# A change to a kernel

A Trainium2 kernel in raw Bass. Each change is traced through the code before it is run; then its result is given, and at the end why.

## The inputs

From the reference program:

~~~python
D_MODEL = 1024
BATCH = 1
SEQ = 256
DEPTH = 1
PLE_DIM = 256
EPS = 1e-6
ROPE_THETA = 10000.0
MOBA_HEADS = 8
MOBA_HEAD_DIM = 64
MOBA_BLOCK = 256
MOBA_TOPK = 3
MOBA_Q_CHUNK = 16
MOBA_WIDTH = MOBA_HEADS * MOBA_HEAD_DIM
MLA_HEADS = 8
MLA_Q_LORA = 256
MLA_KV_LORA = 128
MLA_NOPE_DIM = 64
MLA_ROPE_DIM = 32
MLA_V_DIM = 64
MLA_QK_DIM = MLA_NOPE_DIM + MLA_ROPE_DIM
MLA_WIDTH = MLA_HEADS * MLA_V_DIM
MLA_Q_BLOCK = 128
N_EXPERTS = 32
TOP_K = 4
D_EXPERT = 1024
SWIGLU_LIMIT = 7.0
SWIGLU_ALPHA = 1.702
EXPERT_ROW_BLOCK = 128
IN_SPLITS = (MOBA_WIDTH, MOBA_WIDTH, MOBA_WIDTH, MLA_Q_LORA, MLA_KV_LORA, MLA_ROPE_DIM, D_MODEL, D_MODEL)
D_IN = 3 * MOBA_WIDTH + MLA_Q_LORA + MLA_KV_LORA + MLA_ROPE_DIM + 2 * D_MODEL
DEPTH_2 = 2
CONV_WIDTH = D_MODEL // 2
CONV_HEADS = 8
CONV_K = 3
POOL_WIDTH = D_MODEL // 2
POOL_WINDOWS = (2, 4, 8, 16)
POOL_GROUPS = len(POOL_WINDOWS)
POOL_GROUP_DIM = POOL_WIDTH // POOL_GROUPS
MIX_WIDTH = CONV_WIDTH + POOL_WIDTH
def setup_inputs(seed=0):
    out = dict(first_inputs(seed))
    for name, value in second_inputs(seed + 1).items():
        if name != "x":
            out[name + "_2"] = value
    return out
def setup_inputs(seed=0):
    import zlib
    import numpy as np
    out = dict(_drawn_inputs(seed))
    spreads = {}
    factors = {'moba_q_norm': 3.107,
     'moba_k_norm': 3.696,
     'mla_q_lat_norm': 6.933,
     'mla_kv_lat_norm': 4.156,
     'mla_q_norm': 2.918,
     'mla_k_norm': 4.051,
     'b_gate_up': 7.992,
     'b_down': 8.0,
     'g_ple': 39.664,
     'b_ada_2': 3.136,
     'g_post_2': 4.135}
    for name, (base, spread) in spreads.items():
        noise = np.random.default_rng([zlib.crc32(name.encode()), seed]).standard_normal(out[name].shape)
        drawn = base * np.exp(spread * noise) if base else spread * noise
        out[name] = __import__('jax').numpy.asarray(drawn.astype(out[name].dtype))
    for name, factor in factors.items():
        out[name] = (out[name] * factor).astype(out[name].dtype)
    return out
~~~

## The kernel

This version passes the check below. Parts that the changes do not touch are left out, as marked.

~~~python
import numpy as np
import concourse.bass as bass
from concourse import mybir
from contextlib import ExitStack
P = 128
S, D = 256, 1024
HALVES = S // P
KC = D // P
HEADS, HD = 8, 64
QL, KVL, ROPE, QK = 256, 128, 32, 96
NOPE, VD = 64, 64
E, TOPK, F = 32, 4, 1024
CAP = 64
# ... lines 14 to 35 left out
C_ID, C_BEFORE, C_ONES, C_SLOT = 0, P, 2 * P, 3 * P
# ... lines 37 to 51 left out
def shape_constants():
# ... lines 53 to 76 left out
    inv = np.stack([1.0 / np.minimum(np.arange(1, S + 1), w) for w in POOL_WINDOWS]).astype(np.float32)
    return c, np.ascontiguousarray(np.broadcast_to(inv.reshape(1, -1), (P, 4 * S)))
def build(nc, t, out):
# ... lines 80 to 83 left out
    V, G, A, T = nc.vector, nc.gpsimd, nc.scalar, nc.tensor
    ds = bass.ds
    ctx = ExitStack()
    with ctx:
# ... lines 88 to 98 left out
        HN = sb("HN", [P, HALVES, D])
        HT = sb("HT", [P, KC, S])
        const = sb("const", [P, NCONST])
        arena = sb("arena", [P, 72 * 256])
# ... lines 103 to 105 left out
        tok_low = rounded("tok_low", "HN", [P, HALVES, KC, P])
        tok_high = rounded("tok_high", "arena", [P, HALVES, KC, P], 48 * 256)
# ... lines 108 to 110 left out
        HT_r, HN_r = rounded("HT_r", "HT", [P, KC, S]), rounded("HN_r", "HN", [P, KC, S])
        tabs = sb("tabs", [P, 4 * HALVES * HD + 4 * HALVES * ROPE])
        gains = sb("gains", [P, 2 * HD + 2 * QK + E])
# ... lines 114 to 116 left out
        wr = sb("wr", [P, KC, E])
        posm = sb("posm", [P, HALVES, PCOLS + 2])
        gain8 = sb("gain8", [P, KC])
        mix8 = sb("mix8", [P, KC])
        wtok = sb("wtok", [P, HALVES, PCOLS])
        st = sb("st", [P, 128])
        cwide = sb("cwide", [P, KC, 2 * ADA_COLS - 1])
        nextra = sb("nextra", [P, 1], i32)
        top_i = sb("top_i", [P, HALVES, 8], u32)
        ps = ctx.enter_context(nc.psum_tensor("ps", [P, 8, 512], fp32))
        def view(kb, n, pattern=None, **kw):
            a = arena[:, kb * 256:kb * 256 + n]
            return a.rearrange(pattern, **kw) if pattern else a
        ident = const[:, C_ID:C_ID + P]
        before = const[:, C_BEFORE:C_BEFORE + P]
# ... lines 132 to 134 left out
        hn_flat = HN[:].rearrange("p a b -> p (a b)")
        ht_flat = HT[:].rearrange("p a b -> p (a b)")
        ada_rows = [view(24, 512), ht_flat[:, 1024:1536]]
        ada_mods = [view(26, 512, "p (r n) -> p r n", r=4), ht_flat[:, 1536:2048].rearrange("p (r n) -> p r n", r=4)]
        gate = [view(0, HALVES * D, "p (a b) -> p a b", a=HALVES), view(24, HALVES * D, "p (a b) -> p a b", a=HALVES)]
# ... lines 140 to 145 stand in the diff
        qTa = hn_flat[:, 0:D].rearrange("p (a b) -> p a b", a=4)
        kTa = hn_flat[:, D:2 * D].rearrange("p (a b) -> p a b", a=4)
        qm = view(36, HALVES * HEADS * QK, "p (a b) -> p a b", a=HALVES)
        km = view(42, HALVES * HEADS * QK, "p (a b) -> p a b", a=HALVES)
# ... lines 150 to 155 stand in the diff
        lat = view(66, HALVES * 416, "p (a b) -> p a b", a=HALVES)
        prob = view(66, 2 * 384, "p (a b) -> p a b", a=2)
        probT = view(69, 2 * 384, "p (a b) -> p a b", a=2)
        scratch = arena[:, 24 * 256 + 128:26 * 256]
        lg, mask, ex, em, pm = [scratch[:, 64 * i:64 * i + 64].rearrange("p (a b) -> p a b", a=HALVES) for i in range(5)]
        top_v = scratch[:, 320:336].rearrange("p (a b) -> p a b", a=HALVES)
        top_f = scratch[:, 336:352].rearrange("p (a b) -> p a b", a=HALVES)
        xg = view(0, KC * P, "p (a b) -> p a b", a=KC)
        yslot = [view(4 + 2 * i, 512) for i in range(2)]
# ... lines 165 to 171 stand in the diff
                      for i, low in ((2, HT_r), (3, HN_r))]
        W3 = PAD + S
        U = view(32, 4 * W3, "p (a b) -> p a b", a=4)
        WA = arena[:, 36 * 256 + 64:36 * 256 + 64 + 4 * W3].rearrange("p (a b) -> p a b", a=4)
        WB = arena[:, 40 * 256 + 128:40 * 256 + 128 + 4 * W3].rearrange("p (a b) -> p a b", a=4)
        diag, conv = WB[:, :, PAD:W3], WA[:, :, PAD:W3]
        PL, SG, T1, UA = [view(45 + 4 * i, D) for i in range(4)]
        rdiag = [U[:, h, PAD:PAD + P] for h in range(HALVES)]
        Z = arena[:, 61 * 256:61 * 256 + 4 * (S + 2)].rearrange("p (a b) -> p a b", a=4)
        invw = arena[:, 65 * 256 + 32:65 * 256 + 32 + D]
        wpool = arena[:, 69 * 256 + 64:69 * 256 + 64 + 512].rearrange("p (a b) -> p a b", a=4)
        pin = ht_flat[:, 0:HALVES * 256].rearrange("p (a b) -> p a b", a=HALVES)
        pT = tabs[:, 0:2 * S].rearrange("p (a b) -> p a b", a=2)
        YG = view(49, 2 * D, "p (a b) -> p a b", a=HALVES)
        yT3 = hn_flat.rearrange("p (a b) -> p a b", a=KC)
        TM = HALVES * HD
# ... lines 188 to 192 left out
            ltab.append([tabs[:, o + j * LT:o + (j + 1) * LT] for j in range(2)])
            o += 2 * LT
        g_mq, g_mk = gains[:, 0:HD], gains[:, HD:2 * HD]
        g_lq, g_lk = gains[:, 2 * HD:2 * HD + QK], gains[:, 2 * HD + QK:2 * HD + 2 * QK]
        b_rt = gains[:, 2 * HD + 2 * QK:2 * HD + 2 * QK + E]
# ... lines 198 to 204 stand in the diff
        bias_high bias_ready pick_ready pickw_ready esel0_ready esel1_ready xg_ready gather_done gu_used
        g_ready mid_ready sig_ready hid_ready scatT_done scat_ready hidT_full hidT_ready
        y_ready sc_ready sc_used
        pads_set ple_sums ple_sig x_cols x_ready
        l_sums l_rdiag l_pooled l_gp_sig l_ga_sig l_conv l_diag l_yhalf l_ysum l_tmp l_step
# ... lines 210 to 214 left out
        full1, moved1 = [sem(f"full1_{p}") for p in range(4)], [sem(f"moved1_{p}") for p in range(4)]
# ... lines 216 to 218 left out
        def ordinals(uses):
            fills, moves, at = [0] * 4, [0] * 4, {}
            for name, p, chunks in uses:
                at[name] = (p, fills[p], moves[p], chunks)
                moves[p] += 1
                fills[p] += chunks is None
            return at, fills, moves
        N = None
        order1 = [(name, kh) for name in ("q", "k", "lat", "v") for kh in range(2)]
        order1 += [("ada0", i) for i in range(2 * ADA_COLS)]
        order1 += [(name, kh) for name in ("ga0", "ga1", "gb0", "gb1") for kh in range(2)]
# ... lines 230 to 232 left out
        at1 = {c: n for n, c in enumerate(order1)}
        def used1(name):
            return 1 + max(n for c, n in at1.items() if c[0] == name)
        U1, _, _ = ordinals([("hT0", 0, N), ("hT1", 1, N), ("q", 2, used1("q")), ("vec", 1, N), ("k", 0, used1("k")),
                             ("lat", 1, used1("lat")), ("v", 2, used1("v")), ("qTa", 0, N), ("kTa", 1, N),
# ... lines 238 to 244 stand in the diff
        ADA_BANK = 7
        U3, _, _ = ordinals([("pT", 2, N), ("pp0", 0, 1), ("pp1", 2, 1), ("hT0", 1, N), ("hT1", 3, N),
                             ("g0", 1, 3), ("g1", 3, 5)])
        UL, LF, LM = ordinals([("hT0", 0, N), ("hT1", 1, N), ("up", 2, 2), ("gp", 3, 4), ("ua", 0, 6), ("mix", 1, N),
                               ("ca", 2, 8), ("ba", 3, 10), ("ga", 0, 12), ("gpb", 1, N), ("y0", 2, 15), ("y1", 3, 16)])
        def filled(eng, name):
            p, fills, _, chunks = U1[name]
            if chunks:
                eng.wait_ge(s["chunk_used1"], chunks)
            else:
                eng.wait_ge(full1[p], fills + 1)
            return p
        def moved(eng, name):
            eng.wait_ge(moved1[U1[name][0]], U1[name][2] + 1)
            return U1[name][0]
        def free(pe, name):
            if U1[name][2]:
                pe.wait_ge(moved1[U1[name][0]], U1[name][2])
            return U1[name][0]
# ... lines 264 to 287 left out
        def flat(p, n=1024, at=0):
            return ps[:, 2 * p:2 * p + 2, :].rearrange("p a b -> p (a b)")[:, at:at + n]
# ... lines 290 to 296 left out
        w_in_v = t["w_in"][0].rearrange("(p k) n -> p k n", k=KC)
        GROUP1 = ["q", "k", "lat", "v", "ga0", "ga1", "gb0", "gb1"]
# ... lines 299 to 344 left out
        def _(sp):
# ... lines 346 to 365 left out
            for n, (src, a, b) in enumerate(chunks1):
                if n == used1("ada0") + SLOTS1 + 1:
                    ada_moved(0)
                if n >= SLOTS1:
                    sp.wait_ge(s["chunk_used1"], n - SLOTS1 + 1)
# ... lines 371 to 394 left out
            def phase1_left(q):
                of_chunks = [n for n in range(N1) if n % SLOTS1 // 2 == q]
                if of_chunks:
                    sp.wait_ge(s["chunk_used1"], max(of_chunks) + 1)
            sp.wait_ge(s["y_done"], 2)
# ... lines 400 to 419 left out
            for n, (src, a, b) in enumerate(chunks3):
# ... lines 421 to 430 left out
        def _(pool):
# ... lines 432 to 435 left out
            def b2(a, w):
                return a.unsqueeze(1).to_broadcast([P, HALVES, w])
# ... lines 438 to 445 left out
            def power(w0, n):
                powers[0] += 1
                pool.wait_ge(s["pow_in"], powers[0])
                G.tensor_tensor(st[:, w0:w0 + n], st[:, w0:w0 + n],
                                const[:, C_MHALF:C_MHALF + 1].to_broadcast([P, n]),
# ... lines 451 to 453 left out
            for i, g in ((0, g_mq), (1, g_mk)):
                table(mtab[i], const[:, C_MCOS:C_MSIN], const[:, C_MSIN:C_LCOS], g, HD)
            for i, g in ((0, g_lq), (1, g_lk)):
                last = table(ltab[i], const[:, C_LCOS:C_LSIN], const[:, C_LSIN:C_SEL], g[:, NOPE:QK], ROPE)
            last.then_inc(s["tables_done"], 1)
            power(16, 16)
            power(32, 16)
# ... lines 461 to 467 stand in the diff
                    rows = raw_bias[r0:r0 + E, :]
                    pool.dma_start(rows[:, 0:1024].rearrange("p (u n) -> p u n", u=2), gate_up[:, :, g, :]
                                   ).then_inc(s["bias_in"], 16)
                    pool.dma_start(rows[:, 1024:1536], t["b_down"][0, :, g * 512:g * 512 + 512]
                                   ).then_inc(s["bias_in"], 16)
# ... lines 473 to 491 left out
        def _(act):
            act.dma_start(ident, t["consts"][:, 0:P]).then_inc(s["ident_in"], 16)
            act.dma_start(mix8[:], t["g_mix"][0].rearrange("(p k) -> p k", k=KC)).then_inc(s["mix_in"], 16)
            act.dma_start(gain8[:], t["g_ffn"][0].rearrange("(p k) -> p k", k=KC)).then_inc(s["gain_in"], 16)
            act.wait_ge(s["cwide_zero"], 1)
            A.activation(st[:, 126:127], cwide[:, 0, 0:1], ACT.Square)
            def scaled(p, done, dst, n, gain):
                for i in range(n):
                    last = A.activation(dst(i), flat(p, S, i * S), ACT.Copy, scale=gain(i))
                last.then_inc(done[p], 1)
            def move(name, dst, src):
                p = filled(act, name)
                A.copy(dst, src(p)).then_inc(moved1[p], 1)
# ... lines 505 to 510 left out
            scaled(filled(act, "hT0"), moved1, lambda i: HT[:, i, :], 4, lambda i: cols(mix8, i))
            for h in range(HALVES):
                A.activation(HN[:, h, :], X[:, h, :], ACT.Square, accum_out=st[:, 118 + h:119 + h]).then_inc(s["x_sums"], 1)
# ... lines 514 to 516 left out
            A.copy(colA[:], ps[:, 2 * p, 0:NA])
            A.copy(colB[:], ps[:, 2 * p + 1, 0:NB]).then_inc(moved1[p], 1)
            moved(act, "vec")
            A.activation(st[:, 100:108], colB[:, B_C:B_C + KC], ACT.Sigmoid).then_inc(s["c_sigmoid"], 1)
# ... lines 521 to 523 left out
            for name, dst in (("qTa", qTa), ("kTa", kTa)):
                move(name, dst, lambda p: flat(p).rearrange("p (a b) -> p a b", a=4))
            scaled(filled(act, "latT"), moved1, lambda i: latT[i], 3, lambda i: cols(colA, A_LAT + i))
            act.wait_ge(s["pow_out"], 4)
            for h in range(HALVES):
                p = filled(act, f"qm{h}")
                A.activation(qm[:, h, :], flat(p, 768), ACT.Copy, scale=st[:, h:h + 1]).then_inc(moved1[p], 1)
            for h in range(HALVES):
                p = filled(act, f"kv{h}")
                A.activation(kv[:, h, :], flat(p), ACT.Copy, scale=st[:, 2 + h:3 + h]).then_inc(moved1[p], 1)
            def ada_out(l):
# ... lines 535 to 540 stand in the diff
                act.wait_ge(s["scored"], h + 1)
                c = 64 + h // HEADS * 16 + h % HEADS
                A.activation(prob[:, b, 0:P], prob[:, b, 0:P], ACT.Exp, bias=st[:, 48 + 2 * b:49 + 2 * b],
                             scale=scale, accum_out=st[:, c:c + 1])
                A.activation(prob[:, b, P:3 * P], prob[:, b, P:3 * P], ACT.Exp, bias=st[:, 49 + 2 * b:50 + 2 * b],
                             scale=scale, accum_out=st[:, c + 8:c + 9]).then_inc(s["prob_done"], 1)
                if h % 4 == 3:
# ... lines 548 to 559 stand in the diff
                move(f"mT{j}", mT[:, 4 * j:4 * j + 4, :].rearrange("p a b -> p (a b)"), flat)
            act.wait_ge(s["bias_in"], 16 * 8)
            A.copy(bias[:], raw_bias).then_inc(s["bias_high"], 1)
            for h in range(HALVES):
                act.wait_ge(s["x_half"], h + 1)
                A.activation(HN[:, h, :], X[:, h, :], ACT.Square, accum_out=st[:, h:h + 1]).then_inc(s["ffn_sums"], 1)
                p = filled(act, f"fT{h}")
                A.copy(HT[:, 0:4, h * P:h * P + P], flat(p, 512).rearrange("p (a b) -> p a b", a=4)
                       ).then_inc(s["fT_high"], 1)
                act.wait_ge(s["pow_out"], FFN_NORM + h)
                A.activation(tok_high[:, h], X[:, h, :].rearrange("p (q k) -> p k q", k=KC), ACT.Copy,
# ... lines 571 to 576 left out
            with act.Fori(0, extra * PAIRS + PAIRS) as i:
                for e in range(2):
                    act.wait_ge(s["g_ready"], i * 2 + (e + 1))
                    A.activation(sig, glu, ACT.Sigmoid, scale=ALPHA).then_inc(s["sig_ready"], 1)
                    if e == 0:
                        act.wait_ge(s["scatT_done"], i + (1 + FIRST))
                        act.wait_ge(s["sc_ready"], i * 2 + 2)
                        A.copy(scat, ps[:, 4, :].rearrange("p (h v b) -> p h v b", h=HALVES, v=2)
                               ).then_inc(s["scat_ready"], 1)
                    act.wait_ge(s["hidT_full"], i * 2 + (e + 1))
                    A.copy(hidT, ps[:, 4, :]).then_inc(s["hidT_ready"], 1)
                    act.wait_ge(s["chunk_used2"], i * (2 * GROUPS) + (e * GROUPS + GROUPS))
                    for g in range(2):
                        at = 64 * (g ^ e)
                        last = A.copy(yslot[g][at:at + CAP, :], ps[at:at + CAP, 5, :])
                    last.then_inc(s["y_ready"], 1)
            def w_split(m):
# ... lines 594 to 597 left out
                A.copy(high_of(m), slot3(n)).then_inc(s["w_highs"], 1)
            cols_moved = [0]
            def columns(j, ps_of, func, **of):
                for i in (4 * j, 4 * j + 1):
                    last = A.activation(HT[:, i, :], ps_of(i % 4), func, **{a: f(i) for a, f in of.items()})
# ... lines 603 to 605 left out
                A.copy(xT_r[0][:, 4 * j:4 * j + 2, :], HT[:, 4 * j:4 * j + 2, :]).then_inc(s["x_highs"], 1)
# ... lines 607 to 610 left out
            A.copy(pT, flat(p, 512).rearrange("p (a b) -> p a b", a=2)).then_inc(moved3[p], 1)
            for j in range(2):
                p = filled3(act, f"hT{j}")
                columns(j, lambda i: flat(p, S, i * S), ACT.Copy, scale=lambda i: cols(colA, A_PLE + i))
            for h in range(HALVES):
                A.activation(HN[:, h, :], X[:, h, :], ACT.Square, accum_out=st[:, h:h + 1]).then_inc(s["ple_sums"], 1)
# ... lines 617 to 637 left out
            for l in range(LAYERS):
# ... lines 639 to 647 left out
                A.copy(U[:, :, PAD:W3], flat(p).rearrange("p (a b) -> p a b", a=4)).then_inc(movedL[p], 1)
# ... lines 649 to 651 left out
                A.activation(SG, flat(p), ACT.Sigmoid).then_inc(s["l_gp_sig"], 1)
# ... lines 653 to 655 left out
                A.copy(UA, flat(p)).then_inc(movedL[p], 1)
# ... lines 657 to 660 left out
                A.activation(SG, flat(p), ACT.Sigmoid).then_inc(s["l_ga_sig"], 1)
                p = filledL(act, l, "gpb")
                movedL_(act, l, "ca")
                A.copy(UA, flat(p)).then_inc(movedL[p], 1)
# ... lines 665 to 679 left out
        def _(dve):
            steps = [0]
            def run(ins):
                steps[0] += 1
                ins.then_inc(s["dve_step"], 1)
# ... lines 685 to 692 left out
            V.tensor_tensor(HT[:, 4:KC, :], flat(p).rearrange("p (a b) -> p a b", a=4),
                            mix8[:, 4:KC].unsqueeze(2).to_broadcast([P, 4, S]), ALU.mult).then_inc(moved1[p], 1)
# ... lines 695 to 729 left out
            def rope(x, tab, w, done):
# ... lines 731 to 738 left out
                run(V.tensor_tensor(x, x, tb[0].to_broadcast([P, HALVES, HEADS, w]), ALU.mult))
# ... lines 740 to 746 left out
            def moba_ready(i, raw, done):
                moved(dve, raw)
                mean_squares(moba[i], HD, 16 + 16 * i)
                unit_heads(moba[i], HD, 16 + 16 * i)
                rope(four(moba[i], HD), mtab[i], HD, done)
            moba_ready(0, "q", "q_ready")
            moba_ready(1, "k", "k_ready")
            moved(dve, "lat")
            sq = SQ[:, 0:HALVES * 384].rearrange("p (a b) -> p a b", a=HALVES)
            run(V.tensor_tensor(sq, lat[:, :, 0:384], lat[:, :, 0:384], ALU.mult))
            join()
            run(V.tensor_reduce(st[:, 0:2], sq[:, :, 0:QL], AX, ALU.add))
            run(V.tensor_reduce(st[:, 2:4], sq[:, :, QL:384], AX, ALU.add))
            join()
            run(V.tensor_scalar(st[:, 0:2], st[:, 0:2], 1.0 / QL, EPS, ALU.mult, ALU.add))
            V.tensor_scalar(st[:, 2:4], st[:, 2:4], 1.0 / KVL, EPS, ALU.mult, ALU.add).then_inc(s["pow_in"], 1)
            power()
            moved(dve, "kv0")
            moved(dve, "kv1")
            kvh = kv.rearrange("p a (h d) -> p (a h) d", d=NOPE + VD)
            run(V.tensor_copy(km.rearrange("p a (h d) -> p (a h) d", d=QK)[:, :, 0:NOPE], kvh[:, :, 0:NOPE]))
            run(V.tensor_copy(four(km, QK)[:, :, :, NOPE:QK],
                              lat[:, :, 384:416].unsqueeze(2).to_broadcast([P, HALVES, HEADS, ROPE])))
            join()
            def mla_step(i):
                x, tag, g = ((qm, "mlaq_ready", g_lq), (km, "mlak_ready", g_lk))[i // 3]
                if i == 0:
                    moved(dve, "qm0")
                    moved(dve, "qm1")
# ... lines 776 to 779 left out
                else:
                    xs = x.rearrange("p a (h d) -> p (a h) d", d=QK)
                    run(V.tensor_tensor(xs[:, :, 0:NOPE], xs[:, :, 0:NOPE],
                                        g[:, 0:NOPE].unsqueeze(1).to_broadcast([P, 16, NOPE]), ALU.mult))
                    rope(four(x, QK)[:, :, :, NOPE:QK], ltab[i // 3], ROPE, tag)
            def score(h):
                b, scale = h % 2, (HD if h < HEADS else QK) ** -0.5
                bank = 2 * b
                dve.wait_ge(s["s_full"], h + 1)
                if h >= 2:
                    dve.wait_ge(s["t_full"], h - 1)
                run(V.tensor_tensor_reduce(out=prob[:, b, 0:P], in0=ps[:, bank, 0:P], in1=causal[:, 0:P], scale=1.0,
                                           scalar=-3e38, op0=ALU.add, op1=ALU.max,
                                           accum_out=st[:, 48 + 2 * b:49 + 2 * b]))
                V.tensor_tensor_reduce(out=prob[:, b, P:3 * P], in0=ps[:, bank, P:3 * P], in1=causal[:, P:3 * P],
                                       scale=1.0, scalar=-3e38, op0=ALU.add, op1=ALU.max,
                                       accum_out=st[:, 49 + 2 * b:50 + 2 * b]).then_inc(s["s_free"], 1)
                dve.wait_ge(s["s_free"], h + 1)
                join()
                V.tensor_scalar(st[:, 48 + 2 * b:50 + 2 * b], st[:, 48 + 2 * b:50 + 2 * b], -scale, None,
                                ALU.mult).then_inc(s["scored"], 1)
            def out_of_t(h):
                dve.wait_ge(s["t_full"], h + 1)
# ... lines 803 to 816 stand in the diff
                    mod_columns(0, 2 * p, moved1[p], U1["mod0"][2] + 1)
                for h in range(h0, h0 + HEADS + 1):
# ... lines 819 to 828 stand in the diff
                part = slice(g * 512, g * 512 + 512)
                p = filled(dve, f"A{g}")
                V.tensor_tensor(merged[:, :, part], gate[0][:, :, part], pair(p), ALU.mult).then_inc(moved1[p], 1)
                moved(dve, f"A{g}")
                p = filled(dve, f"B{g}")
                V.tensor_tensor(tmp, gate[1][:, :, part], pair(p), ALU.mult).then_inc(moved1[p], 1)
                moved(dve, f"B{g}")
                V.tensor_tensor(merged[:, :, part], merged[:, :, part], tmp, ALU.add).then_inc(s["merged_done"], 1)
                dve.wait_ge(s["merged_done"], g + 1)
            def x_sum(h):
# ... lines 839 to 841 left out
                else:
                    dve.wait_ge(s["chunk_used1"], used1("o1"))
                for g, b in enumerate((p, q)):
                    part = X[:, h, g * 512:g * 512 + 512]
                    ins = V.tensor_tensor(part, part, ps[:, 2 * b + h, :], ALU.add)
# ... lines 847 to 850 left out
                    else:
                        run(ins)
                if h:
                    moved(dve, "o0")
                    moved(dve, "o1")
# ... lines 856 to 859 left out
            def columns_of_x(h):
                p = filled(dve, f"fT{h}")
                V.tensor_copy(HT[:, 4:8, h * P:h * P + P], flat(p, 512, 512).rearrange("p (a b) -> p a b", a=4)
# ... lines 863 to 868 left out
            def low_part(h):
                dve.wait_ge(s["tok_highs"], h + 1)
                V.scalar_tensor_tensor(tok_low[:, h], X[:, h, :].rearrange("p (q k) -> p k q", k=KC), st[:, h:h + 1],
                                       tok_high[:, h].bitcast(fp32), ALU.mult, ALU.subtract).then_inc(s["tok_lows"], 1)
            def choose(h):
                dve.wait_ge(s["rt_full"], h + 1)
                run(V.scalar_tensor_tensor(lg[:, h, :], ps[:, RT_BANK, h * E:h * E + E], st[:, h:h + 1], b_rt,
                                           ALU.mult, ALU.add))
                join()
                run(V.max(top_v[:, h, :], lg[:, h, :]))
                join()
                V.tensor_scalar(st[:, 4 + h:5 + h], top_v[:, h, 0:1], -1.0, None, ALU.mult).then_inc(s["lg_ready"], 1)
                run(V.max_index(top_i[:, h, :], top_v[:, h, :], lg[:, h, :]))
                join()
                run(V.tensor_copy(top_f[:, h, :], top_i[:, h, :]))
                join()
                for j in range(TOPK):
# ... lines 886 to 888 left out
                    else:
                        ins = V.scalar_tensor_tensor(mask[:, h, :], slots[:, 0:E], idx, mask[:, h, :],
# ... lines 891 to 936 left out
            def pick_tokens(c):
                both = [P, HALVES, 2, CAP]
# ... lines 939 to 941 left out
            def gathered():
                V.tensor_tensor(xg, flat(1).rearrange("p (a b) -> p a b", a=KC),
                                gain8[:].unsqueeze(2).to_broadcast([P, KC, P]), ALU.mult).then_inc(s["xg_ready"], 1)
# ... lines 945 to 959 left out
            def add_scattered(n, h):
                dve.wait_ge(s["sc_ready"], n + 1)
                dve.wait_ge(s["sc_used"], n + FIRST)
                V.tensor_tensor(X[:, h, :], X[:, h, :], flat(3), ALU.add).then_inc(s["sc_used"], 1)
# ... lines 964 to 1034 left out
            for g in range(2):
# ... lines 1036 to 1043 left out
                for h in range(HALVES):
                    dve.wait_ge(s["l_tmp"], 2 * g + h + 1)
                    part = X[:, h, g * 512:g * 512 + 512]
                    ins = V.tensor_tensor(part, part, T1h[:, h, :], ALU.add)
# ... lines 1048 to 1057 left out
            def norm_half(l, h):
# ... lines 1059 to 1061 left out
                V.tensor_scalar(rdiag[h], ident, st[:, 2 + h:3 + h], None, ALU.mult).then_inc(s["l_rdiag"], 1)
            for h in range(HALVES):
                norm_half(0, h)
            for l in range(LAYERS):
# ... lines 1066 to 1102 left out
                V.tensor_tensor(diag.rearrange("p a (b c) -> p a b c", b=2),
                                ident.unsqueeze(1).unsqueeze(1).to_broadcast([P, 4, 2, P]),
                                gp.unsqueeze(3).to_broadcast([P, 4, 2, P]), ALU.mult).then_inc(s["l_diag"], 1)
                p = lfilled("gp")
                dve.wait_ge(s["l_gp_sig"], l + 1)
                V.tensor_tensor(T1, SG, flat(p), ALU.mult).then_inc(movedL[p], 1)
# ... lines 1109 to 1144 left out
                V.tensor_tensor(T1, SG, flat(p), ALU.mult).then_inc(movedL[p], 1)
# ... lines 1146 to 1154 left out
                def weigh(g, h):
                    dve.wait_ge(s["l_ysum"], l * 4 + (2 * h + g + 1))
                    p = UL[f"y{g}"][0]
                    ins = V.tensor_tensor(YG[:, h, g * 512:g * 512 + 512], ps[:, 2 * p + h, :],
# ... lines 1159 to 1181 left out
        def _(pe):
# ... lines 1183 to 1187 left out
            def features(p, src, n=4, w=P):
                for k in range(n):
                    for h in range(HALVES):
                        last = T.transpose(flat(p, P, k * S + h * P)[0:w], src(k, h), ident)
                return last
            pe.wait_ge(s["ident_in"], 16)
            for h in range(HALVES):
                pe.wait_ge(s[f"x{h}_in"], 16)
                for k in range(KC):
# ... lines 1197 to 1199 left out
                    if h and k % 4 == 3:
                        last.then_inc(full1[p], 1)
            def project(gi, kh, halves=(0, 1)):
# ... lines 1203 to 1210 left out
                if halves[-1]:
                    last.then_inc(s["chunk_used1"], 1)
            def ada_part(l, i):
                c = at1[(f"ada{l}", i)]
                chunk(c)
                for k in range(4):
                    at, n = 32 * k, 4 * (i % 2) + k
                    last = T.matmul(ps[at:at + ADA_COLS, ADA_BANK, :],
                                    cwide[:, n, ADA_COLS - 1 - i // 2:2 * ADA_COLS - 1 - i // 2],
                                    slot1(c, 4, 512)[:, k, :], start=i == 0, stop=i == 2 * ADA_COLS - 1)
                last.then_inc(s["chunk_used1"], 1)
# ... lines 1222 to 1224 left out
            def mod_sums(l, bank, done):
                pe.wait_ge(s["ada_in"], 256 * (l + 1))
                for r in range(4):
                    last = T.matmul(ps[:, bank, 0:24], ada_mods[l][0:24, r, :],
                                    ident[0:24, 0:24].rearrange("p (c j) -> p j c", c=4), start=r == 0, stop=r == 3)
                last.then_inc(done, 1)
            for gi in range(4):
                for kh in range(2):
                    project(gi, kh)
                if gi == 0:
                    pe.wait_ge(s["vec_in"], 16 * 11)
                    p = free(pe, "vec")
                    T.transpose(ps[:, 2 * p, 0:NA], vec_rows[0:NA, 0, :], ident[0:NA, 0:NA])
                    T.transpose(ps[:, 2 * p + 1, 0:NB], vec_rows[0:NB, 1, :], ident[0:NB, 0:NB]).then_inc(full1[p], 1)
            pe.wait_ge(s["cwide_ready"], 1)
            ada_parts(0, 0, 4)
            for name, ready, x in (("qTa", "q_ready", moba[0]), ("kTa", "k_ready", moba[1])):
                pe.wait_ge(s[ready], 1)
                p = free(pe, name)
                features(p, lambda k, h: x[:, h, k * P:k * P + P]).then_inc(full1[p], 1)
            ada_parts(0, 4, 6)
            moved(pe, "lat")
            p = free(pe, "latT")
            features(p, lambda k, h: lat[:, h, k * P:k * P + P], 3).then_inc(full1[p], 1)
            ada_parts(0, 6, 8)
            moved(pe, "latT")
            pe.wait_ge(s["wuq_in"], 16)
            for h in range(HALVES):
                p = free(pe, f"qm{h}")
                for b, (c0, n) in enumerate(((0, 512), (512, 256))):
                    for k in range(2):
                        last = T.matmul(ps[:, 2 * p + b, 0:n], latT[k][:, h * P:h * P + P], wuq[:, k, c0:c0 + n],
                                        start=k == 0, stop=k == 1)
                last.then_inc(full1[p], 1)
            ada_parts(0, 8, 12)
            pe.wait_ge(s["wukv_in"], 16)
            for h in range(HALVES):
                p = free(pe, f"kv{h}")
                for b in range(2):
                    last = T.matmul(ps[:, 2 * p + b, :], latT[2][:, h * P:h * P + P], wukv[:, b * 512:b * 512 + 512],
                                    start=True, stop=True)
                last.then_inc(full1[p], 1)
            def scores(h):
                bank = 2 * (h % 2)
                if h < HEADS:
                    q, k = [a[64 * (h % 2):64 * (h % 2) + HD, h // 2, :] for a in (qTa, kTa)]
                else:
                    q, k = qTb[0:QK, h - HEADS, :], kTb[0:QK, h - HEADS, :]
                if h >= 2:
                    pe.wait_ge(s["s_free"], h - 1)
                T.matmul(ps[:, bank, 0:P], q[:, 0:P], k[:, 0:P], start=True, stop=True)
# ... lines 1276 to 1286 stand in the diff
                def v(half):
                    if h < HEADS:
                        return moba[2][:, half, c:c + HD]
                    return kv[:, half, (h - HEADS) * (NOPE + VD) + NOPE:(h - HEADS + 1) * (NOPE + VD)]
                pt = probT[:, h % 2, :]
# ... lines 1292 to 1301 stand in the diff
                if h < HEADS:
                    scores(h)
                    project(4 + h // 4, h // 2 % 2, (h % 2,))
                if 1 <= h <= HEADS:
                    transpose_probs(h - 1)
                if h >= 2:
                    weigh_values(h - 2)
            pe.wait_ge(s["t_free"], HEADS)
            pe.wait_ge(s["s_free"], HEADS)
            for tag, ready, x in (("qTb", "mlaq_ready", qm), ("kTb", "mlak_ready", km)):
                pe.wait_ge(s[ready], 1)
                for j in range(2):
                    p = free(pe, f"{tag}{j}")
                    features(p, lambda k, h: x[:, h, (4 * j + k) * QK:(4 * j + k + 1) * QK], w=QK
                             ).then_inc(full1[p], 1)
            p = free(pe, "mod0")
            mod_sums(0, 2 * p, full1[p])
            for name in ("qTb0", "qTb1", "kTb0", "kTb1", "mod0"):
                moved(pe, name)
            for h in range(HEADS, 2 * HEADS + 2):
                if h < 2 * HEADS:
                    scores(h)
                    project(4 + h // 4, h // 2 % 2, (h % 2,))
                if HEADS + 1 <= h <= 2 * HEADS:
                    transpose_probs(h - 1)
                if h >= HEADS + 2:
# ... lines 1328 to 1348 stand in the diff
            for j in range(2):
                pe.wait_ge(s["merged_done"], j + 1)
                p = free(pe, f"mT{j}")
                features(p, lambda k, h: merged[:, h, (4 * j + k) * P:(4 * j + k + 1) * P]).then_inc(full1[p], 1)
            def out_product(h, g, parts=(0, 1)):
                for kh in parts:
                    n = at1[(f"o{g}", kh)]
                    chunk(n)
                    moved(pe, f"mT{kh}")
                    p = free(pe, f"o{g}")
                    for k in range(4):
                        last = T.matmul(ps[:, 2 * p + h, :], mT[:, 4 * kh + k, h * P:h * P + P],
                                        slot1(n, 4, 512)[:, k, :], start=kh + k == 0, stop=4 * kh + k == KC - 1)
                    if h:
                        last.then_inc(s["chunk_used1"], 1)
                if g > h and kh:
                    last.then_inc(s["half_out"], 1)
            def columns_of_x(h):
                pe.wait_ge(s["x_half"], h + 1)
                p = free(pe, f"fT{h}")
                for k in range(KC):
                    last = T.transpose(flat(p, P, k * P), X[:, h, k * P:k * P + P], ident)
                last.then_inc(full1[p], 1)
            def route(h):
                pe.wait_ge(s["fT_high"], h + 1)
                moved(pe, f"fT{h}")
                pe.wait_ge(s["wr_gained"], 1)
                for k in range(KC):
                    last = T.matmul(ps[:, RT_BANK, h * E:h * E + E], HT[:, k, h * P:h * P + P], wr[:, k, :],
                                    start=k == 0, stop=k == KC - 1)
                last.then_inc(s["rt_full"], 1)
            def count(n, half, h):
                return T.matmul(ps[:, POS_BANK, n:n + E], half, mask[:, h, :], start=h == n == 0, stop=h == 1 or n == 0,
                                skip_group_check=True)
# ... lines 1383 to 1402 left out
            def gather_term(j, k, h, part, first):
                return T.matmul(ps[:, 2 + j, k % 4 * P:k % 4 * P + P], part[:, h, k, :],
                                pick[:, h].rearrange("p e n -> p (e n)"),
                                start=first, stop=h == 1 and part is tok_low, skip_group_check=True)
# ... lines 1407 to 1416 left out
            def side_by_side(bank, lhsT, w, swapped, stop):
                for g in range(2):
                    at = 64 * (g ^ swapped)
# ... lines 1420 to 1507 left out
            features(p, lambda k, h: pin[:, h, k * P:k * P + P], 2).then_inc(full3[p], 1)
            pe.wait_ge(s["sc_used"], extra * E + (E + 2 + FIRST))
            for j in range(2):
                p = U3[f"hT{j}"][0]
                features(p, lambda k, h: X[:, h, (4 * j + k) * P:(4 * j + k + 1) * P]).then_inc(full3[p], 1)
# ... lines 1513 to 1635 left out
~~~

## The check

Each version is built for the chip and then run in the instruction-level simulator with its race detector on. The run must end, and the outputs must be finite and agree with the reference within bounds. A version can fail by a data race, a semaphore race, a deadlock, NaN or inf, wrong values, a read of memory that it has not written, or a refusal by the build. The simulator fills memory that was never written with NaN and refuses most reads of bytes that still belong to an earlier tile.

## Change 1, to the kernel above

~~~diff
--- before.py
+++ after.py
@@ -140,6 +140,7 @@
         wukv = view(42, D)
         qTb = view(8, HEADS * S, "p (a b) -> p a b", a=HEADS)
         kTb = view(16, HEADS * S, "p (a b) -> p a b", a=HEADS)
+        yT = hn_flat.rearrange("p (a b) -> p a b", a=KC)
         latT = [view(70, S), view(71, S), view(60, S)]
         mT = view(8, KC * S, "p (a b) -> p a b", a=KC)
         moba = [view(24 + 4 * i, HALVES * 512, "p (a b) -> p a b", a=HALVES) for i in range(3)]
@@ -150,6 +151,7 @@
         wuq = view(48, 2 * 768, "p (a b) -> p a b", a=2)
         kv = view(48, HALVES * D, "p (a b) -> p a b", a=HALVES)
         merged = kv
+        shares_of = [view(28, 512, "p (b h n) -> p b h n", b=2, h=HALVES), view(44, 512, "p (b h n) -> p b h n", b=2, h=HALVES)]
         SQ = view(56, HALVES * 768)
         vec_rows = view(56, 2 * P, "p (a b) -> p a b", a=2)
         SW = view(62, 1024)
@@ -165,7 +167,7 @@
         glu, sig, upc, hid, hidT = [view(8 + 2 * i, 512) for i in range(5)]
         scat = view(18, 2 * HALVES * P, "p (h v b) -> p h v b", h=HALVES, v=2)
         pickw = view(20, HALVES * 3 * CAP, "p (h v b) -> p h v b", h=HALVES, v=3)
-        raw_bias = hn_flat[:, 512:2048]
+        raw_bias = ht_flat[:, 0:3 * 512]
         more_bins = [view(32, 2 * SLOT, "p (a b) -> p a b", a=2), view(56, 2 * SLOT, "p (a b) -> p a b", a=2)]
         w_high = [ring_highs[:, i, :] for i in range(4)] + [arena_highs[:, i, :] for i in range(2)]
         xT_r, yT_r = [[arena_highs[:, i, :].rearrange("p (a b) -> p a b", a=KC), low[:]]
@@ -198,7 +200,7 @@
         names = """x0_in x1_in ident_in mix_in const_in vec_in gain_in wuq_in wukv_in wr_in bias_in p_in inv_in wpool_in
         out_stored dve_step pow_in pow_out tables_done
         x_sums mod1_full mod1_moved c_sigmoid cwide_zero cwide_ready q_ready k_ready mlaq_ready mlak_ready
-        s_full s_free scored prob_done t_full t_free pv_done y_done
+        s_full s_free scored prob_done shares_in t_full t_free pv_done y_done
         gates_open merged_done half_out x_half wr_gained ffn_sums fT_high fT_low rt_full lg_ready mask_done expd pos_full
         tok_highs tok_lows routed
         ada_out ada_in chunk_used1 chunk_used2 chunk_used3
@@ -238,7 +240,7 @@
                              ("latT", 2, N), ("qm0", 0, N), ("qm1", 1, N), ("kv0", 2, N), ("kv1", 0, N),
                              ("ga0", 2, used1("ga0")), ("ga1", 2, used1("ga1")),
                              ("qTb0", 2, N), ("qTb1", 0, N), ("kTb0", 1, N), ("mod0", 0, N), ("kTb1", 2, N),
-                             ("gb0", 2, used1("gb0")), ("gb1", 2, used1("gb1")), ("yTa", 2, N), ("yTb", 0, N),
+                             ("gb0", 2, used1("gb0")), ("gb1", 2, used1("gb1")),
                              ("A0", 1, used1("A0")), ("B0", 2, used1("B0")), ("A1", 0, used1("A1")),
                              ("B1", 1, used1("B1")), ("mT0", 2, N), ("mT1", 0, N), ("o0", 1, used1("o0")),
                              ("o1", 2, used1("o1")), ("fT0", 0, N), ("fT1", 2, N)])
@@ -461,7 +463,7 @@
             power(0, 4)
             power(16, 16)
             power(32, 16)
-            moved(pool, "yTb")
+            pool.wait_ge(s["chunk_used1"], used1("gb1"))
             gate_up = t["b_gate_up"][0].rearrange("e (u g n) -> e u g n", u=2, g=2)
             for g in range(2):
                 for r0 in (64 * g, 64 * g + E):
@@ -535,6 +537,9 @@
                 act.wait_ge(s["chunk_used1"], used1(f"ada{l}"))
                 for r in range(0, P, 32):
                     A.copy(ada_rows[l][r:r + ADA_COLS, :], ps[r:r + ADA_COLS, ADA_BANK, :]).then_inc(s["ada_out"], 1)
+            def out_of_attention(br):
+                act.wait_ge(s["pv_done"], HEADS * (br + 1))
+                A.copy(yT[:, 4 * br:4 * br + 4, :].rearrange("p a b -> p (a b)"), flat(3)).then_inc(s["y_done"], 1)
             ada_out(0)
             for h in range(2 * HEADS):
                 b, scale = h % 2, (HD if h < HEADS else QK) ** -0.5
@@ -548,12 +553,12 @@
                     br, g = h // HEADS, h % HEADS // 4
                     normed(f"g{'ab'[br]}{g}", gate[br][:, :, g * 512:g * 512 + 512])
                 if h == HEADS - 1:
+                    out_of_attention(0)
                     for dst, tag in ((qTb, "qTb"), (kTb, "kTb")):
                         for j in range(2):
                             move(f"{tag}{j}", dst[0:QK, 4 * j:4 * j + 4, :],
                                  lambda p: flat(p)[0:QK].rearrange("p (a b) -> p a b", a=4))
-            move("yTa", HT[:, 0:4, :].rearrange("p a b -> p (a b)"), flat)
-            move("yTb", HT[:, 4:8, :].rearrange("p a b -> p (a b)"), flat)
+            out_of_attention(1)
             for i in range(2):
                 A.activation(gate[i], gate[i], ACT.Sigmoid).then_inc(s["gates_open"], 1)
             for j in range(2):
@@ -803,14 +808,15 @@
                 if h >= 2:
                     dve.wait_ge(s["pv_done"], h - 1)
                 V.tensor_copy(probT[:, h % 2, :], ps[:, 2 * (h % 2) + 1, 0:3 * P]).then_inc(s["t_free"], 1)
-            def normalise(br):
-                dve.wait_ge(s["pv_done"], HEADS * (br + 1))
-                r = st[:, 64 + 16 * br:80 + 16 * br]
-                run(V.reciprocal(r, r))
+            def shares_of_rows(h):
+                c = 64 + h // HEADS * 16 + h % HEADS
+                sums = st[:, c:c + 9:8]
+                dve.wait_ge(s["prob_done"], h + 1)
+                run(V.reciprocal(sums, sums))
                 join()
-                V.tensor_tensor(HN[:, br, :].rearrange("p (a d) -> p a d", d=HD),
-                                flat(3).rearrange("p (a d) -> p a d", d=HD),
-                                r.unsqueeze(2).to_broadcast([P, 16, HD]), ALU.mult).then_inc(s["y_done"], 1)
+                both = [P, HALVES, P]
+                V.tensor_tensor(shares_of[h // HEADS][:, h % 2], ident.unsqueeze(1).to_broadcast(both),
+                                sums.unsqueeze(2).to_broadcast(both), ALU.mult).then_inc(s["shares_in"], 1)
             for h0 in (0, HEADS):
                 if h0:
                     p = filled(dve, "mod0")
@@ -819,10 +825,10 @@
                     if h < h0 + HEADS:
                         score(h)
                     if h > h0:
+                        shares_of_rows(h - 1)
                         out_of_t(h - 1)
                     if h0 == 0 and h < 6:
                         mla_step(h)
-                normalise(h0 // HEADS)
             dve.wait_ge(s["gates_open"], 2)
             tmp = view(16, HALVES * 512).rearrange("p (a b) -> p a b", a=HALVES)
             for g in range(2):
@@ -1276,11 +1282,12 @@
                 T.matmul(ps[:, bank, P:3 * P], q[:, P:S], k, start=True, stop=True).then_inc(s["s_full"], 1)
             def transpose_probs(h):
                 bank = 2 * (h % 2) + 1
-                pe.wait_ge(s["prob_done"], h + 1)
+                pe.wait_ge(s["shares_in"], h + 1)
                 if h >= 2:
                     pe.wait_ge(s["t_free"], h - 1)
                 for b in range(3):
-                    last = T.transpose(ps[:, bank, b * P:b * P + P], prob[:, h % 2, b * P:b * P + P], ident)
+                    last = T.matmul(ps[:, bank, b * P:b * P + P], prob[:, h % 2, b * P:b * P + P],
+                                    shares_of[h // HEADS][:, h % 2, min(b, 1), :], start=True, stop=True)
                 last.then_inc(s["t_full"], 1)
             def weigh_values(h):
                 c = h % HEADS * HD
@@ -1292,10 +1299,10 @@
                 if h == 0:
                     pe.wait_ge(s["ada_out"], 4)
                 pe.wait_ge(s["t_free"], h + 1)
-                T.matmul(ps[:, 6, c:c + HD], pt[:, 0:P], v(0), start=True, stop=True)
-                T.matmul(ps[:, 7, c:c + HD], pt[:, P:2 * P], v(0), start=True, stop=False)
-                T.matmul(ps[:, 7, c:c + HD], pt[:, 2 * P:3 * P], v(1), start=False, stop=True
-                         ).then_inc(s["pv_done"], 1)
+                at, bank, n = HD * (h % 2), 6 + h % HEADS // 4, h % HEADS // 2 % 2 * S
+                T.matmul(ps[at:at + HD, bank, n:n + S], v(0), pt[:, 0:S], start=True, stop=False, skip_group_check=True)
+                T.matmul(ps[at:at + HD, bank, n + P:n + S], v(1), pt[:, S:S + P], start=False, stop=True,
+                         skip_group_check=True).then_inc(s["pv_done"], 1)
             for name in ("qTa", "kTa", "qm0", "kv0", "kv1"):
                 moved(pe, name)
             for h in range(HEADS + 2):
@@ -1328,21 +1335,15 @@
                     if h == HEADS + 2:
                         pe.wait_ge(s["y_done"], 1)
                     weigh_values(h - 2)
-            for br, name in enumerate(("yTa", "yTb")):
-                pe.wait_ge(s["y_done"], br + 1)
-                p = free(pe, name)
-                if br:
-                    pe.wait_ge(s["t_free"], 2 * HEADS)
-                features(p, lambda k, h: HN[:, br, h * 512 + k * P:h * 512 + k * P + P]).then_inc(full1[p], 1)
             for g in range(2):
                 for br, name in enumerate(("A", "B")):
                     c = at1[(f"{name}{g}", 0)]
                     chunk(c)
-                    moved(pe, "yTb" if br else "yTa")
+                    pe.wait_ge(s["y_done"], br + 1)
                     p = free(pe, f"{name}{g}")
                     for h in range(HALVES):
                         for k in range(4):
-                            last = T.matmul(ps[:, 2 * p + h, :], HT[:, 4 * br + k, h * P:h * P + P],
+                            last = T.matmul(ps[:, 2 * p + h, :], yT[:, 4 * br + k, h * P:h * P + P],
                                             slot1(c, 4, 512)[:, k, :], start=k == 0, stop=k == 3)
                     last.then_inc(s["chunk_used1"], 1)
                 ada_parts(1, 4 * g, 4 * g + 4)
~~~

### Trace

1. Hunks in order.
   - `yT` added over all of `hn_flat`, [P,8,256].
   - `shares_of` added at arena units 28..30 and 44..46.
   - `raw_bias` moves from `hn_flat[:, 512:2048]` to `ht_flat[:, 0:1536]`.
   - Semaphore `shares_in` added.
   - `yTa`, `yTb` leave the U1 slot list.
   - Pool's wait on `yTb` becomes `chunk_used1 >= used1("gb1")`.
   - ACT gains `out_of_attention`, replacing two moves.
   - DVE swaps `normalise` for `shares_of_rows`.
   - PE's probability transposes become matmuls by a diagonal.
   - `weigh_values` writes transposed outputs to banks 6 and 7.
   - The yT transposes go, and A/B read `yT`.

2. `yT` lies over qTa (columns 0..1023) and kTa (1024..2047). Can ACT overwrite them while scores read? `out_of_attention(0)` waits `pv_done >= 8`. That increment is on PE's weigh_values(7), issued at trip 9, after scores(7) at trip 7. The Trainium skill's TensorE page states that matmuls start and complete in program order, so all qTa and kTa reads are over. Branch 1 writes columns 1024.. after pv_done 16. Closed.

3. `shares_of[0]` at 28..30 is inside moba[1] (28..32). The k rows were read by the kTa transposes, and PE waits `moved(pe, "kTa")` before scores(0); DVE's first share write waits `prob_done` 1, which follows those scores. Gate[1] spans 24..32 and ACT writes it first at h=11, after its wait on scores past 8; PE read shares_of[0] last in transpose_probs(7), before those scores. That explains the second buffer at 44..46, inside km (42..48). PE reads km for kTb, waits `moved` of kTb1, and only then runs scores(8); the first write there follows prob_done 9. The wukv bytes are older still. Ordered by those waits.

4. Share slots by parity: does the DVE overwrite a slot PE still reads? At DVE trip h, `shares_of_rows(h-1)` writes slot (h-1)%2, last read by transpose_probs(h-3). At h=3, score(3) has waited t_full >= 2, covering transpose 1, while slot 0 needs only transpose 0. At h=8 there is no score, but score(7) waited t_full 6, covering transpose 5; slot 1 needs 5. Branch 1 ends alike at h=16: score(15) waited t_full 14, covering transpose 13. Within the function the reciprocal passes through `run` and `join()` before the product. PE's new wait `shares_in >= h+1` is met only by DVE, one per head, and carries prob_done with it. Nothing is left open here.

5. Values. `st[:, c:c+9:8]` takes c and c+8, the sums of row half 0 and half 1 that ACT's accum_out wrote. `in1` broadcasts them to [P,2,128] against ident. A matmul gives lhsT.T @ rhs, so block b becomes prob[q,k]/sum[q] at [k,q]. `min(b,1)` gives share 0 to block 0 and share 1 to blocks 1 and 2, matching columns 0:P and P:3P. The three start=True writes share a bank but touch disjoint columns and nothing accumulates, so clearing bits loses nothing. The causal diagonal keeps the sums positive, hence no inf times 0.

6. weigh_values: h=0 gives at 0, bank 6, n 0; h=3 gives at 64, bank 6, n 256; h=7 gives at 64, bank 7, n 256. The first matmul covers all 256 queries with v(0); the second adds v(1) to n+128..n+256. The first sets its bits on quadrants at..at+63 and the second follows directly, so it accumulates. Does the start of head 2 harm head 0 in the same quadrants and bank? It clears bits but not data, and head 0 is closed. M=64 at partition 64 is a legal column tile. Flat(3) column block k is 2*(bank-6)+n/256 = (h%8)//2, and partition is 64*(h%2)+d, so feature = 128k+partition, the same order the old transposes made. All 128x1024 elements are written.

7. Banks 6 and 7: h=0 still waits ada_out 4. At PE trip 10, `y_done >= 1` precedes weigh_values(8), so ACT has read branch 0. ada_parts(1) writes bank 7 after B0's `y_done >= 2`. Next, the removed `t_free >= 2*HEADS` guard: A0 uses slot 1, banks 2 and 3, and bank 3 is read by out_of_t(15). weigh_values(15), earlier on PE, waits t_free 16, which also follows score(15) and bank 2. Removing the two uses makes A1 follow mod0 on slot 0 and B0 follow gb1 on slot 2; `free` takes recomputed counts.

8. Deadlock at ACT trip 7: `out_of_attention(0)` waits pv_done 8. PE needs shares_in 8 and t_free 8, and DVE needs prob_done 8, already given at that trip. PE's wait for qTb moves comes only after its loop. ga1 was projected at PE trip 7 before. No cycle.

9. `raw_bias` now lies over HT. Readers of HT are the projections through gb1. The count is 8 + 12 ada0 + 8 = 28 in PE issue order, and the last half of gb1 at trip 15 gives it; Pool's wait covers them. A/B no longer read HT. ACT copies raw_bias after bias_in 128.

10. Does the DVE's `V.tensor_copy(HT[:, 4:8, ...])`, overlapping columns 1024..1535, run before raw_bias is read? fT0 is full after mT1's move and x_half 1; mT1's move precedes ACT's bias copy, so these alone do not order it. The consumer of `bias_high` and its place are in lines left out. In the version that passes, ACT writes HN[:,0], over the old raw_bias, with only `x_half >= 1` between; any second reader of raw_bias must therefore finish before x_half 1, and a reader that waits bias_high orders ACT's copy too. The fT0 transposes wait x_half 1, so the HT writes follow. This rests on that consumer preceding x_half; likely, not printed.

11. ada_rows[1] also overlaps columns 1024..1535. No ada_out(1) stands in ACT's printed lines before the bias copy, so it comes later on ACT. SP's wait on y_done 2 now comes from ACT, after pv_done 16, which still implies every attention read by PE and every t_free.

12. No certain fault was found. The riskiest access is the DVE write of HT columns 1024.. against the reads of raw_bias, ordered through `pe.wait_ge(s["x_half"], h + 1)` if the bias split precedes it. A data race there is the remaining risk; a pass is the forecast.

Verdict before the run: it passes the check (chance of passing: 80 in 100).

### Result

The version failed with a data race.

~~~text
RaceCondition: Single-core race (core 0)
READ(arena) without proper synchronization with prior op WRITE(arena) which is Activation instruction #78, but this READ is only synchronized with Activation instructions through #77.
Prior Instruction I-986 : ACT Activation wait:S[chunk_used1]>=28 out=[dt.float32@arena_set+6656:[[18432, 128], [1, 512]]] in=[dt.float32@ps_set+2048:[[4096, 128], [1, 512]], 0, dt.float32@st_set+118:[[128, 128], [1, 1]], 0] func=ActivationFunctionType.Copy 
Current Instruction I-991 : ACT Activation out=[dt.float32@arena_set+6144:[[18432, 128], [1, 2048]]] in=[dt.float32@arena_set+6144:[[18432, 128], [1, 2048]], 0, 1, 0] func=ActivationFunctionType.Sigmoid  update:S[gates_open]++1
~~~

## Trying a fix

The prior write, I-986 (#78), waits chunk_used1 >= 28 and covers arena 6656..7167: row half 0 of gate[1] (base 6144) for gb1. I-991, the second in-place gate Sigmoid, reads 6144..8191. ACT's last wait before it is pv_done 16. That follows prob_done 16, which precedes the gb1 normed call at h=15, so it vouches only through #77. Before change 1, gb1's slot 2 passed to yTa: PE's free waited for the gb1 move, and ACT's move("yTa") waited for that fill. Removing yTa cut this return path. A repair must give ACT completion of its gb1 writes; a wait at their reader does so directly. Gate columns written at h=3, 7 and 11 precede prob_done 16. normed is unprinted, but likely increments moved1 once, as free's count requires.

~~~diff
--- before.py
+++ after.py
@@ -560,4 +560,5 @@
                                  lambda p: flat(p)[0:QK].rearrange("p (a b) -> p a b", a=4))
             out_of_attention(1)
+            moved(act, "gb1")
             for i in range(2):
                 A.activation(gate[i], gate[i], ACT.Sigmoid).then_inc(s["gates_open"], 1)
~~~

The wait takes the recomputed count of slot 2 and covers both row halves if normed increments on its last write. The increment is already issued on ACT, so no cycle arises. The next one on that slot is DVE's for B0, after gates_open 2 and thus after this wait. The remaining risk is a later race that this one hid, chiefly raw_bias in HT against the fT0 moves, whose bias consumer is unprinted. A pass is more likely than not. Chance of passing: 83 in 100.

The patched version passed the check.

The pass confirms that the added wait cures the missing order (not run on a chip). It also bears out the guess at the unprinted `normed`, that its `moved1` increment covers both row halves of gb1. No part of the change is lost. The wait stands ahead of both Sigmoids though the first, on `gate[0]`, does not need it; between the two it would also serve. The forecast's `raw_bias` race was not reported.

## Why change 1 failed

The rule that decides the case: the checker does not take queue order on ACT as completion, so a read of ACT's own write needs a wait that descends from that write or from a later ACT compute instruction, or an explicit drain. `pv_done` 16 descends from an Exp issued before `normed`. The round trip through PE in `move("yTa", ...)` protected the Sigmoid before.

Chip harm is unclear. The Trainium skill's Vector page measures stale same-engine reads, one of them with a ScalarE accumulator output, but finds one intervening Vector op enough. Here the copy in `out_of_attention(1)` and the first Sigmoid lie between.

The trace in hindsight. No step visited `A.activation(gate[i], gate[i], ACT.Sigmoid)`, the neighbour just after the replaced moves.

Step 7 lists what left with the removed block, but for PE alone: "the removed `t_free >= 2*HEADS` guard". It saw that B0 comes to follow gb1 on slot 2, yet treated this as a slot count and did not ask which ACT waits had rested on that slot. Step 8 examined `out_of_attention(0)` for deadlock and did not examine what `out_of_attention(1)` confirms to ACT.

The printed order was enough: `.then_inc(s["prob_done"], 1)` stands before `normed` at h=15, and `pv_done` 16 depends on nothing ACT does later. Earlier gate pieces are followed by further `prob_done` increments; gb1 is not.

Step 12 forecast a pass and named the wrong access as the riskiest. The remaining risk of step 10, DVE's HT write against `raw_bias`, is untouched by the repair, and the patched version passed, so the check reported no race there. The 28 in step 9 agrees with the message.

To carry over. When a change replaces a move that waited on another engine's round trip, list which earlier writes of the same engine that wait confirmed, and check that, for each of them that is read or overwritten later, some wait or explicit drain before that access still covers it.
